# A change to a kernel

A Trainium2 kernel in raw Bass. Each change is traced through the code before it is run; then its result is given, and at the end why.

## The inputs

From the reference program:

~~~python
D_MODEL = 1024
BATCH = 1
SEQ = 256
DEPTH = 2
HEAD_DIM = 64
ROPE_THETA = 500000.0
ROT_DIM = HEAD_DIM // 4
GRID_W = 64
EPS = 1e-6
NEG_INF = -1e30
QBLK = 128
A_HEADS = 3 * D_MODEL // (4 * HEAD_DIM)
A_WIDTH = A_HEADS * HEAD_DIM
A_PATTERNS = ((128, 1), (512, 4), (2048, 16))
B_GROUP_DIM = 64
B_GROUPS = D_MODEL // (4 * B_GROUP_DIM)
B_WIDTH = B_GROUPS * B_GROUP_DIM
B_CHUNK = 128
EVEN_IN = 3 * A_WIDTH + 2 * B_WIDTH
C_HEADS = D_MODEL // (2 * HEAD_DIM)
C_Q_RANK = D_MODEL // 4
C_KV_RANK = D_MODEL // 8
C_NOPE = HEAD_DIM
C_ROPE = HEAD_DIM // 2
C_V = HEAD_DIM
D_HEADS = D_MODEL // (2 * HEAD_DIM)
D_KV_HEADS = 2
D_GROUP = D_HEADS // D_KV_HEADS
D_THETA = 10000.0
ODD_IN = C_Q_RANK + C_KV_RANK + C_ROPE + (D_HEADS + 2 * D_KV_HEADS) * HEAD_DIM
N_EXPERTS = 16
EC_FACTOR = 2
EXPERT_FF = 512
N_Q_HEADS = 8
N_KV_HEADS = 2
GROUP = N_Q_HEADS // N_KV_HEADS
WINDOW = 128
ATTN_BLOCK = WINDOW
Q_WIDTH = N_Q_HEADS * HEAD_DIM
KV_WIDTH = N_KV_HEADS * HEAD_DIM
def setup_inputs(seed=0):
    out = dict(first_inputs(seed))
    for name, value in second_inputs(seed + 1).items():
        if name != "x":
            out[name + "_2"] = value
    return out
def setup_inputs(seed=0):
    import zlib
    import numpy as np
    out = dict(_drawn_inputs(seed))
    spreads = {}
    factors = {'even_gmlp_norm': 2.966,
     'even_b_spatial': 2.881,
     'odd_cq_norm': 8.0,
     'odd_ckv_norm': 8.0,
     'odd_dq_norm': 8.0,
     'odd_dk_norm': 8.0,
     'norm_ffn1_2': 4.677,
     'norm_mix_2': 3.495,
     'norm_ffn2_2': 5.541,
     'attn_sinks_2': 18.126,
     'conv_ln_g_2': 22.343,
     'conv_ln_b_2': 23.126,
     'gate_a_b_2': 51.319,
     'gate_x_b_2': 33.801,
     'norm_final_2': 22.141,
     'conv_b_b_2': 8.0,
     'lru_conv_b_2': 4.944,
     'rel_bias_2': 3.226}
    for name, (base, spread) in spreads.items():
        noise = np.random.default_rng([zlib.crc32(name.encode()), seed]).standard_normal(out[name].shape)
        drawn = base * np.exp(spread * noise) if base else spread * noise
        out[name] = jnp.asarray(drawn.astype(out[name].dtype))
    for name, factor in factors.items():
        out[name] = (out[name] * factor).astype(out[name].dtype)
    return out
~~~

## The kernel

This version passes the check below. Parts that the changes do not touch are left out, as marked.

~~~python
from contextlib import ExitStack
import concourse.bass as bass
import numpy as np
from concourse import mybir
F32 = mybir.dt.float32
F32R = mybir.dt.float32r
ACT = mybir.ActivationFunctionType
ALU = mybir.AluOpType
AX = mybir.AxisListType
P = 128
T = 256
NT = T // P
D = 1024
KD = D // P
SLOT = 4096
RING = 6
EPS, LN_EPS = 1e-6, 1e-5
OFF = -1e30
E, CAP = 16, 32
GRP = P // CAP
FF = 2816
FT = FF // P
UNITS = 3 * FT
UNIT = SLOT // 4
NEAR = 64
# ... lines 26 to 36 left out
START, N_SLOTS = {}, 0
for _name, _n in STAGES:
    START[_name] = N_SLOTS
# ... lines 40 to 47 left out
    at, out = 0, {}
# ... lines 49 to 55 left out
def build(nc, stream, ahead, params, consts, buckets, final_rows, x_in, out):
    ctx = ExitStack()
    with ctx:
        def sb(name, shape, dt=F32):
            return ctx.enter_context(nc.sbuf_tensor(name, shape, dt))
        def sem(name):
            return ctx.enter_context(nc.semaphore(name))
        ring = sb("ring", [P, RING, SLOT])
# ... lines 64 to 73 left out
        work_base = nc.sbuf_base
        work = sb("work", [P, 14848])
        stat = sb("stat", [P, 256])
        kept_base = nc.sbuf_base
        kept_slot = sb("kept_slot", [P, SLOT])
        bank = [ctx.enter_context(nc.psum_tensor(f"bank{i}", [P, 512], F32)) for i in range(8)]
# ... lines 80 to 84 left out
        ident, flip = cc("ident"), cc("flip")
        gains = pc("gains").rearrange("p (n k) -> p n k", k=KD)
        W = work
        def region(at, shape):
            n = int(np.prod(shape))
            ap = W[:, at:at + n]
            if len(shape) == 2:
                return ap.rearrange("p (a b) -> p a b", a=shape[0])
# ... lines 93 to 105 stand in the diff
        rec_left = part("rec_left", work_base, 2048, [KD, T])
        TMP = 14848 - 3072
        PROBS = {"a": region(8704, (3, 2, NT * T)), "c": region(9728, (3, 2, NT * T)), "s": region(TMP, (3, 2, NT * T))}
        PROBS_T = {"a": region(11776, (2, 2 * NT * T)), "s": region(9728, (2, 2 * NT * T)), "c": cat}
        const_in = sem("const_in")
# ... lines 111 to 116 stand in the diff
        x_ready = sem("x_ready")
        x_half = sem("x_half")
        x_part = sem("x_part")
        tail_done = sem("tail_done")
# ... lines 121 to 142 left out
        probsT_done = sem("probsT_done")
        heads_done = sem("heads_done")
        norm_done = sem("norm_done")
        cat_hi, cat_low = sem("cat_hi"), sem("cat_low")
# ... lines 147 to 152 stand in the diff
        hcur_out = [sem("hcur_out_act"), sem("hcur_out_dve")]
        expert_gu = sem("expert_gu")
        expert_silu = sem("expert_silu")
        expert_act = sem("expert_act")
# ... lines 157 to 196 left out
        def slot(n):
            return ring[:, n % RING, :]
        def loaded(eng, n):
            eng.wait_ge(slot_in[n % RING], 16 * (n // RING + 1))
        def used(eng, n):
            eng.wait_ge(slot_used[n % RING], n // RING + 1)
        def release(ins, n):
            ins.then_inc(slot_used[n % RING], 1)
        dve_steps = [0]
        def step(eng, ins):
            ins.then_inc(dve_step, 1)
            dve_steps[0] += 1
            eng.wait_ge(dve_step, dve_steps[0])
# ... lines 210 to 298 left out
        gate_r = region(0, (KD, T))
        pad_r = region(2048, (KD, T + LW - 1))
        pad_rf = W[:, 2048:2048 + KD * (T + LW - 1)]
        rec = region(4120, (KD, T))
        dec = region(6168, (KD, T))
        inp = region(8216, (KD, T))
        tnh = region(10264, (KD, T))
        spare = pad_rf[:, 0:2048].rearrange("p (a b) -> p a b", a=KD)
        pick = region(8192, (NT, 512))
        pickg = region(9216, (NT, 512))
        putT = region(10240, (GRP, T))
# ... lines 310 to 317 stand in the diff
        pick_g = region(14336, (NT, P))
        aff = region(14592, (NT, E))
        posT = region(14624, (NT, E))
        top8 = W[0:E, 14656:14664]
        ahead_buf = [region(0, (SLOT,)), region(SLOT, (SLOT,)),
# ... lines 323 to 328 stand in the diff
        up_f = region(5120, (2, T))
        TURNS, TURN_AT = [], {}
        for name, groups in (("n0", raw_groups()), ("a", A_GROUPS), ("cat_a", gated_group()), ("n1", route_groups(1)),
                             ("n2", raw_groups()), ("c1", C1_GROUPS), ("c2", C2_GROUPS), ("c3", C3_GROUPS),
# ... lines 333 to 339 left out
        for name, (first, end) in TURN_AT.items():
# ... lines 341 to 356 left out
        def turn_evac(eng, which, name, lo=0, hi=None):
# ... lines 358 to 378 left out
        def split_evac(eng, which, name, j):
# ... lines 380 to 385 left out
            for kk in range(2):
                k = 2 * j + kk
                src = split_bank(name, g)[:, kk * T:(kk + 1) * T]
                if name in NEAR_TURNS:
                    high, low = near(near_hi, k), near(near_lo, k)
                else:
                    high, low = hT_hi[:, k, :], left_lo[:, k, :]
# ... lines 393 to 438 left out
        def split_high(act, name, u, it=0):
# ... lines 440 to 442 left out
            elif u % 4 == 0 or (name == "a_in" and u == 3):
                act.wait_ge(slot_in[n % RING], 16 * (n // RING + 1) + 16 * it)
# ... lines 445 to 447 left out
        def split_low(v, name, u, it=0):
            n = START[name] + u // 4
            v.wait_ge(hi_done, UNIT_BASE[name] + u + 1 + PASS_UNITS * it)
            low = nc.vector.tensor_tensor(low_buf(name, u), raw_unit(name, u), high_buf(name, u).bitcast(F32),
                                          ALU.subtract)
            low.then_inc(slot_used[n % RING] if slot_end(name, u) else lo_done, 1)
        def high_ready(pe, name, u, it=0):
            pe.wait_ge(hi_done, UNIT_BASE[name] + u + 1 + PASS_UNITS * it)
        def low_ready(pe, name, u, it=0):
            n = START[name] + u // 4
            if slot_end(name, u):
                pe.wait_ge(slot_used[n % RING], n // RING + 1 + it)
            else:
                pe.wait_ge(lo_done, LOW_BASE[name] + low_count(name, u) + (PASS_UNITS - RING) * it)
        PROJ, PROJ_AT = [], {}
# ... lines 463 to 472 left out
        def plain(n, width, last=True):
# ... lines 474 to 520 left out
        def split_proj_pe(pe, name, after=None, rows_done=None):
# ... lines 522 to 524 left out
            for m in range(first, end):
# ... lines 526 to 529 left out
                if m in LAST_ADDS and name in TAILS and name != "r_out":
                    for t in range(NT):
                        for j in range(4):
                            u = 4 * (m - first) + j
                            high = high_buf(name, u).rearrange("p (k c) -> p k c", k=2)
                            low = low_buf(name, u).rearrange("p (k c) -> p k c", k=2)
                            high_ready(pe, name, u)
                            low_ready(pe, name, u)
                            for kk in range(2):
                                for left, right in ((left_hi, high), (left_lo, high), (left_hi, low)):
                                    mm = nc.tensor.matmul(proj_bank(m, t)[:, 0:width],
# ... lines 541 to 543 left out
                                                          skip_group_check=True)
# ... lines 545 to 551 left out
                for j in range(4):
                    u = 4 * (m - first) + j
                    high = high_buf(name, u).rearrange("p (k c) -> p k c", k=2)
# ... lines 555 to 583 left out
        def split_proj(eng, which, name, dst=None, midway=None, after=None, among=None, evac=None, factor=None):
# ... lines 585 to 689 left out
        SS, MS, RS = 64, 68, 70
# ... lines 691 to 740 left out
            nc.gpsimd.tensor_tensor(stat[:, dst:dst + w], stat[:, src:src + w], cc("half")[:, 0:w],
                                    ALU.pow).then_inc(power_out, 1)
# ... lines 743 to 822 left out
        ZX, ZZ, ZM, ZR = 80, 84, 88, 104
# ... lines 824 to 854 left out
        def row_stats_act(act, name):
            p = RAW[name]
            for i in range(2):
                t, cols = HALVES[i]
                quarter_ready(act, p, i)
                nc.scalar.activation(W[:, 13824 + 512 * i:14336 + 512 * i], x[:, t, cols], ACT.Square, scale=D ** -0.5,
                                     accum_out=stat[:, SS + i:SS + i + 1]).then_inc(sq_act, 1)
# ... lines 862 to 896 left out
        def double_norm_act(act):
            def square(i):
                t, cols = HALVES[i]
                quarter_ready(act, 4, i)
                nc.scalar.activation(x_sq[i], x[:, t, cols], ACT.Square, scale=D ** -0.5,
                                     accum_out=stat[:, ZX + i:ZX + i + 1]).then_inc(sq_act, 1)
# ... lines 903 to 966 left out
        band = cc("band")
# ... lines 968 to 1006 left out
        def weigh_pe(pe, name, i):
            g, heads = PAIR_AT[name] + i, HEADS[name][2 * i:2 * i + 2]
            ge(pe, cat_low, g - 1)
            for s in range(NT):
                for hh in range(2):
# ... lines 1012 to 1014 left out
                    mm = nc.tensor.matmul(bank[2 + g % 2][64 * hh:64 * hh + 64, 0:T], heads[hh][2](s),
                                          PROBS_T[name][:, g % 2, at:at + T], start=(s == 0), stop=(s == NT - 1),
                                          skip_group_check=True)
# ... lines 1018 to 1035 left out
        def exp_act(act, name, i):
# ... lines 1037 to 1039 left out
            for hh, head in enumerate(heads):
                for t in range(NT):
# ... lines 1042 to 1044 left out
                    last = nc.scalar.activation(row, src, ACT.Exp, bias=top[:, c:c + 1], scale=1.0 if masked else head[3],
                                                accum_out=sums[:, c:c + 1])
# ... lines 1047 to 1109 left out
        def heads_lo_dve(v, name, i):
            g = PAIR_AT[name] + i
            v.wait_ge(cat_hi, g + 1)
            nc.vector.tensor_tensor(cat_lo[:, i, :], bank[2 + g % 2][:, 0:T], hT_hi[:, i, :].bitcast(F32),
                                    ALU.subtract).then_inc(cat_low, 1)
# ... lines 1115 to 1134 left out
        def rope(v, items, half, signal=None, at=TMP, scratch=W):
# ... lines 1136 to 1161 left out
        def a_mix_dve(v):
# ... lines 1163 to 1193 left out
            def after(c):
                if c == 1:
                    gate_norm()
                elif c == 2:
                    gate_scale()
                elif c == 3:
                    rotate()
                    gate_product()
                elif c == 4:
# ... lines 1203 to 1208 stand in the diff
            def after(c):
                if c == 0:
                    act.wait_ge(proj_free[0], freed(A_IN, 0))
                    act.wait_ge(proj_free[1], freed(A_IN, 1))
                    nc.scalar.activation(uA[:, :, A_Z:A_QK], uA[:, :, A_Z:A_QK], ACT.Gelu_apprx_tanh).then_inc(gelu_done, 1)
                elif c == 4:
# ... lines 1215 to 1384 left out
        iota = cc("iota")
# ... lines 1386 to 1396 left out
        rank_bank = [[bank[5 + 2 * t - PROJ_AT[name][0] % 2] for t in range(NT)] for name in ("a_out", "c_out")]
# ... lines 1398 to 1403 left out
        def moe_pe(pe, l, n0):
# ... lines 1405 to 1407 left out
            def logit(k, t):
                return nc.tensor.matmul(route_bank[l][t][:, 0:E], route_T[:, k, t * P:(t + 1) * P],
                                        router[:, l, k, :], start=(k == 0), stop=(k == KD - 1), skip_group_check=True)
# ... lines 1411 to 1417 left out
            for t in range(NT):
                for k in range(4, KD):
                    if t:
                        pe.wait_ge(*TURN_DONE[turns + k // 2])
                    else:
                        pe.wait_ge(row_out[(turns + k // 2) % 2], l + 1)
# ... lines 1424 to 1439 stand in the diff
                    for gg in range(2):
                        for t in range(NT):
                            mm = nc.tensor.transpose(bank[b][:, gg * T + t * P:gg * T + (t + 1) * P],
                                                     pickg[:, t, (2 * b + gg) * P:(2 * b + gg + 1) * P], ident)
                    mm.then_inc(route_pe, 1)
            def group(g, first, final=False):
                seen = 4 * l + g
                later = 0 if first else 32 * (g - 1)
                for e in range(GRP):
                    na, nb, nd = moe_slots(n0, e, first)
                    def weights(i, n):
                        if n is None:
                            b = HELD.index((e, i))
                            pe.wait_ge(ahead_in[b], 16 * AHEAD_LOADS[b] * (l + 1))
                            return ahead_buf[b]
                        pe.wait_ge(slot_in[n % RING], 16 * (n // RING + 1) + later)
                        return slot(n)
# ... lines 1457 to 1461 left out
                    for half, n in enumerate((na, nb)):
                        if e == 0:
                            pe.wait_ge(hcur_out[half], 4 * l + 1 + g)
                        w = weights(half, n).rearrange("p (k m c) -> p k m c", k=4, m=2)
                        for kk in range(4):
                            for j in range(4):
                                mm = nc.tensor.matmul(bank[4 + e % 2][32 * j:32 * j + 32, 0:256],
                                                      hcur[:, 4 * half + kk, e * CAP:(e + 1) * CAP],
                                                      w[:, kk, :, j * P:(j + 1) * P],
                                                      start=(half == 0 and kk == 0), stop=(half == 1 and kk == 3),
                                                      skip_group_check=True)
                        if half == 0:
# ... lines 1474 to 1476 left out
                    ahead_gather = e == GRP - 1 and not final
                    if ahead_gather:
                        pe.wait_ge(picked, 3 * l + g + 1)
                        gather_pe(pe, 0)
                    pe.wait_ge(expert_act, 4 * seen + e + 1)
                    nc.tensor.transpose(bank[6][:, 0:P], act_e[:, e % 2, :], ident).then_inc(expert_turned, 1)
# ... lines 1483 to 1493 stand in the diff
                                                  w[:, j, i * 256:(i + 1) * 256], start=(j == 0), stop=(j == 3),
                                                  skip_group_check=True)
# ... lines 1496 to 1501 stand in the diff
                    pe.wait_ge(route_act, a + 2)
                    pe.wait_ge(route_dve, d + 6)
                else:
# ... lines 1505 to 1507 left out
                for i in range(4):
                    half, t = divmod(i, 2)
                    mm = nc.tensor.matmul(bank[2 * t + half][:, :], pcur[:, t * P:(t + 1) * P],
                                          ybuf[:, half * 512:(half + 1) * 512], start=first, stop=True,
                                          skip_group_check=True)
# ... lines 1513 to 1523 left out
        def moe_act(act, l, n0):
            q = 1 if l == 0 else 3
            s, d = 5 * l, 6 * l
            act.wait_ge(route_dve, d + 1)
# ... lines 1528 to 1532 left out
            def others():
                act.wait_ge(route_pe, s + 4)
                nc.scalar.activation(pcur, bank[0][:, 0:T], ACT.Copy)
                nc.scalar.activation(putT[:, 1, :], bank[0][:, T:2 * T], ACT.Copy).then_inc(route_act, 1)
            def group(g, first, final=False):
                seen = 4 * l + g
                for e in range(GRP):
                    nd = moe_slots(n0, e, first)[2]
# ... lines 1541 to 1548 left out
                    else:
                        act.wait_ge(slot_used[nd % RING], nd // RING + 1 + (0 if first else 2 * (g - 1)))
# ... lines 1551 to 1563 left out
        def hcur_dve(v, l, q, g=0):
            v.wait_ge(gathered, 8 * l + 2 + 2 * g)
            for k in range(4, KD):
                last = nc.vector.tensor_scalar(hcur[:, k, :], bank[5][:, (k - 4) * P:(k - 3) * P], gains[:, q, k:k + 1],
                                               None, ALU.mult)
            last.then_inc(hcur_out[1], 1)
        def moe_dve(v, l, n0):
            q = 1 if l == 0 else 3
            s, a = 5 * l, 2 * l
            v.wait_ge(route_pe, s + 1)
            for t in range(NT):
                last = nc.vector.tensor_reduce(stat[:, 72 + t:73 + t], route_bank[l][t][:, 0:E], AX.X, ALU.max, negate=True)
            step(v, last)
            nc.vector.tensor_tensor(stat[:, 72:74], stat[:, 72:74], stat[:, RS:RS + NT], ALU.mult).then_inc(route_dve, 1)
            v.wait_ge(route_act, a + 1)
# ... lines 1579 to 1620 stand in the diff
                                      bank[1][:, :]).then_inc(route_dve, 1)
            def group(g, first, final=False):
                seen = 4 * l + g
                for e in range(GRP):
                    nd = moe_slots(n0, e, first)[2]
# ... lines 1626 to 1630 left out
                    if e == GRP - 1 and not final:
                        hcur_dve(v, l, q, g + 1)
                    if e == 0:
                        v.wait_ge(scattered, seen + 1)
                    if nd is None:
                        v.wait_ge(ahead_used, AHEAD * l + HELD.index((e, 2)) + 1)
                    else:
                        v.wait_ge(slot_used[nd % RING], nd // RING + 1 + (0 if first else 2 * (g - 1)))
                    for i in range(2, 4):
# ... lines 1640 to 1645 stand in the diff
            with v.Fori(1, E // GRP - 1) as g:
                group(g, False)
            group(E // GRP - 1, False, True)
            for i in range(4):
# ... lines 1650 to 1657 left out
        def moe_pool(pool, l):
            pool.wait_ge(route_act, 2 * l + 2)
            pool.wait_ge(route_dve, 6 * l + 6)
            with pool.Fori(1, E // GRP) as g:
                pool.wait_ge(gathered, 8 * l + 2 * g)
                for t in range(NT):
                    copy = nc.gpsimd.tensor_copy(pick_g[:, t, :], W[:, bass.ds(g * P + 8192 + 512 * t, P)])
                copy.then_inc(picked, 1)
                pool.wait_ge(scattered, 4 * l + g + 1)
# ... lines 1667 to 1672 stand in the diff
            base, name = FT * i, f"ffn{i}"
            turns, first = FFN_TURNS[name], TURN_AT[FFN_TURNS[name]][0]
            def parts(u):
                return (half(name, u).rearrange("p (k c) -> p k c", k=KD) for half in (high_buf, low_buf))
            def hidden(f, u, which, it):
                out = hidden_bank(f, which)[:, 0:T]
                high, low = parts(u)
                high_ready(pe, name, u, it)
                for k in range(KD):
                    nc.tensor.matmul(out, high[:, k, :], near(near_hi, k), start=(k == 0), stop=False)
                    nc.tensor.matmul(out, high[:, k, :], near(near_lo, k), start=False, stop=False)
# ... lines 1684 to 1726 left out
            def gate_up(f, it=0):
                if f >= 2:
                    pe.wait_ge(ffn_act, base + f - 1 + PASS * it)
                hidden(f, gate_unit(f), 0, it)
                if f == 1 and name == "ffn0":
                    scale_turn_pe(pe, turns)
                hidden(f, up_unit(f), 1, it)
            def down(f, it=0):
                u = down_unit(f)
                high, low = high_buf(name, u), low_buf(name, u)
                high_ready(pe, name, u, it)
                pe.wait_ge(ffn_act, base + f + 1 + PASS * it)
                if f == FT - 1:
# ... lines 1740 to 1763 stand in the diff
                scale_turn_pe(pe, turns)
            gate_up(1)
            down(0)
            with pe.Fori(0, 2) as it:
                for f in range(2, 2 + PASS):
                    gate_up(f, it)
                    down(f - 1, it)
            for f in range(2 + 2 * PASS, FT):
                gate_up(f)
                down(f - 1)
            down(FT - 1)
        def ffn_act_engine(act, i):
            base, name = FT * i, f"ffn{i}"
            def silu(f, it=0):
                act.wait_ge(ffn_scaled, 2 * (base + f) + 1 + 2 * PASS * it)
# ... lines 1779 to 1799 left out
        def ffn_dve(v, i):
            base, name = FT * i, f"ffn{i}"
# ... lines 1802 to 1806 left out
            def product(f, it=0):
                if f >= 2:
                    v.wait_ge(unit_used, UNIT_BASE[name] + down_unit(f - 2) + 1 + PASS_UNITS * it)
                v.wait_ge(ffn_scaled, 2 * (base + f + 1) + 2 * PASS * it)
                v.wait_ge(ffn_silu, base + f + 1 + PASS * it)
                gate, up = silu_f[:, f % 2, :], up_f[:, f % 2, :]
                nc.vector.tensor_tensor(act_f[:, f % 2, :], gate, up, ALU.mult).then_inc(ffn_product, 1)
                nc.vector.tensor_tensor(act_hi[:, f % 2, :], gate, up, ALU.mult).then_inc(ffn_product, 1)
                v.wait_ge(ffn_product, 2 * (base + f + 1) + 2 * PASS * it)
                nc.vector.tensor_tensor(act_lo[:, f % 2, :], act_f[:, f % 2, :], act_hi[:, f % 2, :].bitcast(F32),
                                        ALU.subtract).then_inc(ffn_act, 1)
# ... lines 1818 to 1853 left out
        OPS = [(c, j) for c in range(4) for j in range(KW + 1)]
        odd_s = kept_slot[:, 0:4 * T].rearrange("p (c t) -> p c t", c=4)
        def s_mix_pe(pe):
            n0 = START["s_in"]
            places = [(n0, 0, P), (n0, 2 * P, 3 * P), (n0 + 1, 0, P), (n0 + 1, 2 * P, 3 * P)]
# ... lines 1859 to 1895 left out
            for u, (c, j) in enumerate(MIXED_UNITS):
                high = high_buf("s_out", u).rearrange("p (k c) -> p k c", k=2)
                low = low_buf("s_out", u).rearrange("p (k c) -> p k c", k=2)
# ... lines 1899 to 1907 left out
                if (c, j) == MIXED_UNITS[-1]:
                    low_ready(pe, "s_out", u)
                    for t in range(NT):
                        for kk in range(2):
                            for left, right in ((hT_hi, high), (cat_lo, high), (hT_hi, low)):
                                mm = nc.tensor.matmul(proj_bank(first + c, t)[:, :], left[:, 2 * j + kk, t * P:(t + 1) * P],
                                                      right[:, kk, :], start=False, stop=(kk == 1 and right is low),
                                                      skip_group_check=True)
# ... lines 1916 to 1920 left out
                for kk in range(2):
                    for t in range(NT):
                        for left in (hT_hi, cat_lo):
                            nc.tensor.matmul(proj_bank(first + c, t)[:, :], left[:, 2 * j + kk, t * P:(t + 1) * P],
                                             high[:, kk, :], start=(j == 0 and kk == 0 and left is hT_hi), stop=False,
                                             skip_group_check=True)
# ... lines 1927 to 2050 left out
        def conv_low(v, j):
            g = TURN_AT["cat_s"][0] + j - 2
            v.wait_ge(turn_hi, TURN_DONE[g][1])
            nc.vector.tensor_tensor(cat_lo[:, 2 * j:2 * j + 2, :], silu_s[:, 2 * j - 4:2 * j - 2, :],
                                    hT_hi[:, 2 * j:2 * j + 2, :].bitcast(F32), ALU.subtract).then_inc(turn_lo, 1)
# ... lines 2056 to 2058 left out
        def r_mix_pe(pe):
            turns = TURN_AT["n8"][0]
            def halves(g):
                for i in range(2):
                    u, out = 2 * g + i, bank[(g + 4) % 8][:, i * T:(i + 1) * T]
                    high = high_buf("r_in", u).rearrange("p (k c) -> p k c", k=KD)
                    low = low_buf("r_in", u).rearrange("p (k c) -> p k c", k=KD)
# ... lines 2066 to 2156 left out
        def r_mix_dve(v):
# ... lines 2158 to 2180 left out
            base = len(OPS) - 1
            for g in range(4):
                split_low(v, "r_in", 2 * g + 3)
                v.wait_ge(rec_in, g + 1)
                for i in range(2 * LW):
# ... lines 2186 to 2190 left out
                    else:
                        v.wait_ge(tap_done, base + 2 * (LW - 1) * g + i - 1)
# ... lines 2193 to 2219 left out
            def output_low(j):
                two = slice(2 * j, 2 * j + 2)
                v.wait_ge(rec_hi, j + 1)
                nc.vector.tensor_tensor(cat_lo[:, two, :], tnh[:, two, :], rec_left[:, two, :].bitcast(F32),
                                        ALU.subtract).then_inc(rec_lo, 1)
# ... lines 2225 to 2241 left out
        def _(sp):
            first, early = PCOL["gains"][1], CCOL["eps"][1]
            sp.dma_start(con[:, 0:early], consts[:, 0:early]).then_inc(const_in, 16)
            sp.dma_start(par[:, 0:first], params[:, 0:first]).then_inc(const_in, 16)
            for t in range(NT):
                sp.dma_start(x[:, t, :], x_in[t * P:(t + 1) * P, :]).then_inc(x_loaded[t], 16)
            for u in range(4):
                sp.dma_start(ring[:, 0, u * UNIT:(u + 1) * UNIT], stream[0, :, u * UNIT:(u + 1) * UNIT])\
                  .then_inc(first_in[u] if u < 3 else slot_in[0], 16)
            for s in range(1, RING):
                if s == 2:
                    sp.dma_start(con[:, early:], consts[:, early:]).then_inc(params_in, 16)
                    sp.dma_start(par[:, first:], params[:, first:]).then_inc(params_in, 16)
                sp.dma_start(ring[:, s, :], stream[s, :, :]).then_inc(slot_in[s], 16)
            def refill(n):
                sp.wait_ge(slot_used[n % RING], n // RING)
                sp.dma_start(ring[:, n % RING, :], stream[n, :, :]).then_inc(slot_in[n % RING], 16)
            def refills(first, end):
                aligned = -(-first // RING) * RING
                for n in range(first, min(aligned, end)):
                    refill(n)
                if aligned // RING < end // RING:
                    with sp.Fori(aligned // RING, end // RING) as r:
                        for s in range(RING):
                            sp.wait_ge(slot_used[s], r)
                            sp.dma_start(ring[:, s, :], stream[bass.ds(r * RING + s, 1), :, :]
                                         .rearrange("a p n -> (a p) n")).then_inc(slot_in[s], 16)
                for n in range(max(aligned, end // RING * RING), end):
                    refill(n)
            def ahead_part(l, i, first, end):
                sp.dma_start(ahead_buf[i][:, first:end], ahead[AHEAD * l + i, :, first:end]).then_inc(ahead_in[i], 16)
            def load_early(l):
                name = "c" if l else "a"
                if l:
                    sp.wait_ge(ahead_used, AHEAD * l)
                ahead_part(l, 3, SLOT // 2, SLOT)
                sp.wait_ge(heads_done, PAIR_AT[name] + PAIRS[name])
                ahead_part(l, 0, 0, SLOT)
                ahead_part(l, 1, 0, EARLY_COLS)
            def load_ahead(l):
                sp.wait_ge(x_ready, l + 1)
                ahead_part(l, 1, EARLY_COLS, SLOT)
                ahead_part(l, 2, 0, SLOT)
                sp.wait_ge(route_pe, 5 * l + 1)
                ahead_part(l, 3, 0, SLOT // 2)
            def load_kept(l):
# ... lines 2288 to 2293 stand in the diff
            refills(RING + 2, START["moe0"] + 4)
# ... lines 2295 to 2307 stand in the diff
            sp.wait_ge(stored, 16 * NT)
        @block.scalar
        def _(act):
            def norm(p, q):
# ... lines 2312 to 2317 left out
            moe_act(act, 0, START["moe0"])
# ... lines 2319 to 2399 left out
def rope_table(pos, width, theta):
    half = width // 2
# ... lines 2402 to 2405 left out
def constant_columns():
# ... lines 2407 to 2415 left out
    band = np.where(count > 0, np.log(np.maximum(count, 1)), OFF).astype(np.float32)
    parts = {
        "ident": np.eye(P), "flip": np.eye(P)[::-1], "band": tiles(band * 8),
        "ropeA": table([rope_table(pos, 16, 500000.0)]), "ropeC": table([rope_table(pos, 32, 500000.0)]),
        "ropeD": table([rope_table(pos // 64, 32, 10000.0), rope_table(pos % 64, 32, 10000.0)]),
        "iota": np.tile(np.arange(1, CAP + 1), (P, 1)), "half": np.full((P, 24), -0.5), "eps": np.full((P, 8), EPS),
# ... lines 2422 to 2460 left out
        w, at = s[n].reshape(P, KD, 512), 0
# ... lines 2462 to 2522 left out
def kernel(**inputs):
# ... lines 2524 to 2526 left out
    stream, ahead = weight_stream(i)
# ... lines 2528 to 2539 left out
~~~

## The check

Each version is built for the chip and then run in the instruction-level simulator with its race detector on. The run must end, and the outputs must be finite and agree with the reference within bounds. A version can fail by a data race, a semaphore race, a deadlock, NaN or inf, wrong values, a read of memory that it has not written, or a refusal by the build. The simulator fills memory that was never written with NaN and refuses most reads of bytes that still belong to an earlier tile.

## Change 1, to the kernel above

~~~diff
--- before.py
+++ after.py
@@ -93,13 +93,13 @@
             if len(shape) == 3:
                 return ap.rearrange("p (a b c) -> p a b c", a=shape[0], b=shape[1])
             return ap
-        def part(name, base, at, shape):
-            return nc.alloc_sbuf_tensor_at(name, [P] + shape, F32R, offset=base + 4 * at)
+        def part(name, base, at, shape, past=0):
+            return nc.alloc_sbuf_tensor_at(name, [P] + shape, F32R, offset=base + 4 * at + past)
         hT_hi = part("hT_hi", hT_base, 0, [KD, T])
         norm_lo, cat_lo = part("norm_lo", cat_base, 0, [KD, T]), part("cat_lo", xn_base, 0, [KD, T])
         near_both = nc.alloc_sbuf_tensor_at("near_both", [P, 2, KD, T], F32R, offset=hT_base - NEAR)
         near_lo, near_hi = near_both[:, 0, :, :], near_both[:, 1, :, :]
-        act_hi, act_lo = part("act_hi", work_base, 3072, [2, T]), part("act_lo", work_base, 3584, [2, T])
+        act_hi, act_lo = (part(name, work_base, at, [2, T], NEAR) for name, at in (("act_hi", 3072), ("act_lo", 3584)))
         unit_hi, unit_lo = part("unit_hi", work_base, 5632, [SPLIT, UNIT]), part("unit_lo", work_base, 9728, [SPLIT, UNIT])
         rec_units = [[part(f"rec_unit{b}_{i}", base, at + i * UNIT, [UNIT]) for i in range(2)]
                      for b, (base, at) in enumerate(((kept_base, 0), (kept_base, 2 * UNIT), (work_base, 12352)))]
@@ -111,6 +111,7 @@
         params_in = sem("params_in")
         x_loaded = [sem("x0_loaded"), sem("x1_loaded")]
         first_in = [sem(f"first{u}_in") for u in range(3)]
+        down_in = [sem(f"down{j}_in") for j in range(3)]
         row_power_in = sem("row_power_in")
         slot_in = [sem(f"slot_in{i}") for i in range(RING)]
         slot_used = [sem(f"slot_used{i}") for i in range(RING)]
@@ -147,6 +148,7 @@
         row_turned, row_out = sem("row_turned"), [sem("row_out_act"), sem("row_out_dve")]
         route_pe, route_act, route_dve = sem("route_pe"), sem("route_act"), sem("route_dve")
         picked, staged = sem("picked"), sem("staged")
+        rank_turned = sem("rank_turned")
         ahead_in = [sem(f"ahead_in{i}") for i in range(AHEAD)]
         ahead_used = sem("ahead_used")
         gathered = sem("gathered")
@@ -310,8 +312,11 @@
         hcur = region(11264, (KD, P))
         pcur = region(12288, (T,))
         ybuf = region(12544, (D,))
-        scan_a, scan_b, chosen, placed = (W[0:E, 12544 + T * i:12544 + T * (i + 1)] for i in range(4))
-        ones = W[0:E, 13568:13568 + T]
+        scan_a, scan_b, chosen, placed = (W[0:E, 10240 + T * i:10240 + T * (i + 1)] for i in range(4))
+        ones = W[0:E, 12288:12288 + T]
+        above = [region(8192 + T * i, (T,)) for i in range(NT * GRP)]
+        rank = stat[:, 232:240].rearrange("p (t e) -> p t e", t=NT)
+        TIE = 2.0 ** -120
         silu_e = region(13568, (2, P))
         act_e = region(13824, (2, P))
         actT_e = region(14080, (2, P))
@@ -323,6 +328,7 @@
                      nc.alloc_sbuf_tensor_at("ahead2", [P, SLOT], F32, offset=xn_base),
                      nc.alloc_sbuf_tensor_at("ahead3", [P, SLOT], F32, offset=cat_base), kept_slot]
         AHEAD_LOADS = (1, 2, 1, 2, 1)
+        LAST_DOWN = [START["c_in"] - 1, START["ffn0"] - 1]
         EARLY_COLS = 1536
         silu_f = region(2048, (2, T))
         act_f = region(2560, (2, T))
@@ -1203,6 +1209,12 @@
                     turn_evac(v, 1, "a")
             split_proj(v, 1, "a_in", a_in_dst(1), after=after, factor=lambda eng: row_stats_dve(eng, "n0"))
             attend_dve(v, "a", divided=lambda: split_evac(v, 1, "cat_a", 3))
+            nc.vector.memset(band[:, 0:P], -TIE)
+            step(v, nc.vector.memset(band[:, 2 * P:3 * P], 1.0))
+            step(v, nc.vector.tensor_tensor_scan(band[:, P:2 * P], band[:, 2 * P:3 * P], ident, 0.0, ALU.mult, ALU.add))
+            nc.vector.memset(band[:, 2 * P:3 * P], 0.0)
+            step(v, nc.vector.tensor_tensor(band[:, P:2 * P], band[:, P:2 * P], ident, ALU.subtract))
+            step(v, nc.vector.tensor_scalar(band[:, P:2 * P], band[:, P:2 * P], TIE, -TIE, ALU.mult, ALU.add))
             split_proj(v, 1, "a_out")
             residual_add(v, "a_out", lambda: turn_evac(v, 1, "n1", 0, 2))
         def a_mix_act(act):
@@ -1424,16 +1436,21 @@
                     mm = logit(k, t)
             mm.then_inc(route_pe, 1)
             pe.wait_ge(route_dve, d + 2)
+            for e in range(GRP):
+                for t in range(NT):
+                    mm = nc.tensor.transpose(bank[e][:, t * P:(t + 1) * P], aff[:, t, e:e + 1].to_broadcast([P, P]), ident)
+                mm.then_inc(rank_turned, 1)
             for t in range(NT):
-                mm = nc.tensor.transpose(rank_bank[l][0][0:E, t * P:(t + 1) * P], aff[:, t, :], ident)
+                mm = nc.tensor.transpose(rank_bank[l][1][0:E, t * P:(t + 1) * P], aff[:, t, :], ident)
             mm.then_inc(route_pe, 1)
             pe.wait_ge(route_dve, d + 3)
-            for t in range(NT):
-                mm = nc.tensor.transpose(rank_bank[l][1][:, t * E:(t + 1) * E], placed[:, t * P:(t + 1) * P], ident[0:E, 0:E])
-            mm.then_inc(route_pe, 1)
-            pe.wait_ge(route_dve, d + 4)
             gather_pe(pe, 0)
             gather_pe(pe, 1)
+            def places():
+                pe.wait_ge(route_dve, d + 4)
+                for t in range(NT):
+                    mm = nc.tensor.transpose(bank[2][:, t * E:(t + 1) * E], placed[:, t * P:(t + 1) * P], ident[0:E, 0:E])
+                mm.then_inc(route_pe, 1)
             def others():
                 pe.wait_ge(route_dve, d + 5)
                 for b in range(2):
@@ -1483,11 +1500,19 @@
                     if ahead_gather:
                         gather_pe(pe, 1)
                     pe.wait_ge(expert_actT, 4 * seen + e + 1)
-                    w = weights(2, nd).rearrange("p (j c) -> p j c", j=4)
+                    by_piece = final and e == GRP - 1
+                    if by_piece:
+                        w = slot(nd).rearrange("p (j c) -> p j c", j=4)
+                    else:
+                        w = weights(2, nd).rearrange("p (j c) -> p j c", j=4)
                     if e >= 1:
                         pe.wait_ge(y_out[0], 4 * seen + e)
                         pe.wait_ge(y_out[1], 4 * seen + e)
                     for j in range(4):
+                        if by_piece and j < 3:
+                            pe.wait_ge(down_in[j], 16 * (l + 1))
+                        elif by_piece:
+                            weights(2, nd)
                         for i in range(4):
                             mm = nc.tensor.matmul(bank[7][32 * i:32 * i + 32, 0:256],
                                                   actT_e[:, e % 2, j * CAP:(j + 1) * CAP],
@@ -1496,6 +1521,8 @@
                             if j == 0 and i == 0:
                                 spent(mm, nb)
                     spent(mm, nd)
+                    if first and e == 0:
+                        places()
                     if first and e == 1:
                         others()
                 if first:
@@ -1579,42 +1606,48 @@
             step(v, nc.vector.reciprocal(stat[:, 76:78], stat[:, 74:76]))
             nc.vector.tensor_tensor(aff, aff, stat[:, 76:78].unsqueeze(2).to_broadcast([P, NT, E]),
                                     ALU.mult).then_inc(route_dve, 1)
+            def picked_rows(places, first, end):
+                for t in range(NT):
+                    last = nc.vector.tensor_tensor(pick[:, t, first * CAP:end * CAP].rearrange("p (e c) -> p e c", c=CAP),
+                                                   iota.unsqueeze(1).to_broadcast([P, end - first, CAP]),
+                                                   places[:, t, first:end].unsqueeze(2).to_broadcast([P, end - first, CAP]),
+                                                   ALU.is_equal)
+                return last
+            for e in range(GRP):
+                v.wait_ge(rank_turned, GRP * l + e + 1)
+                for t in range(NT):
+                    last = nc.vector.scalar_tensor_tensor(above[NT * e + t], bank[e][:, 0:T], aff[:, t, e:e + 1],
+                                                          band[:, P - t * P:P - t * P + T], ALU.subtract, ALU.is_gt,
+                                                          accum_out=rank[:, t, e:e + 1])
+            step(v, last)
+            step(v, picked_rows(rank, 0, GRP))
+            for t in range(NT):
+                last = nc.vector.tensor_scalar(pick_g[:, t, :], pick[:, t, 0:P], stat[:, RS + t:RS + t + 1], None, ALU.mult)
+            last.then_inc(route_dve, 1)
             v.wait_ge(route_pe, s + 2)
             nc.vector.memset(ones, 1.0)
-            step(v, nc.vector.tensor_copy(scan_a, rank_bank[l][0][0:E, 0:T]))
+            step(v, nc.vector.tensor_copy(scan_a, rank_bank[l][1][0:E, 0:T]))
             src, dst = scan_a, scan_b
             for _ in range(CAP // 8):
                 step(v, nc.vector.max(top8, src))
                 step(v, nc.vector.match_replace(dst, top8, src, -1.0))
                 src, dst = dst, src
+            hcur_dve(v, l, q)
             step(v, nc.vector.tensor_scalar(chosen, src, -1.0, None, ALU.is_equal))
             step(v, nc.vector.tensor_tensor_scan(dst, ones, chosen, 0.0, ALU.mult, ALU.add))
             nc.vector.tensor_tensor(placed, dst, chosen, ALU.mult).then_inc(route_dve, 1)
-            v.wait_ge(route_pe, s + 3)
-            def picked(places, first, end):
-                for t in range(NT):
-                    last = nc.vector.tensor_tensor(pick[:, t, first * CAP:end * CAP].rearrange("p (e c) -> p e c", c=CAP),
-                                                   iota.unsqueeze(1).to_broadcast([P, end - first, CAP]),
-                                                   places(t)[:, first:end].unsqueeze(2).to_broadcast([P, end - first, CAP]),
-                                                   ALU.is_equal)
-                return last
-            last = picked(lambda t: rank_bank[l][1][:, t * E:(t + 1) * E], 0, GRP)
-            step(v, last)
-            for t in range(NT):
-                last = nc.vector.tensor_scalar(pick_g[:, t, :], pick[:, t, 0:P], stat[:, RS + t:RS + t + 1], None, ALU.mult)
-            last.then_inc(route_dve, 1)
-            step(v, nc.vector.tensor_copy(posT.rearrange("p t e -> p (t e)"), rank_bank[l][1][:, 0:NT * E]))
-            step(v, picked(lambda t: posT[:, t, :], GRP, E))
-            hcur_dve(v, l, q)
-            v.wait_ge(route_dve, 6 * l + 4)
-            for t in range(NT):
-                last = nc.vector.tensor_tensor(pickg[:, t, :].rearrange("p (e c) -> p e c", e=E),
-                                               pick[:, t, :].rearrange("p (e c) -> p e c", e=E),
-                                               aff[:, t, :].unsqueeze(2).to_broadcast([P, E, CAP]), ALU.mult)
-            last.then_inc(route_dve, 1)
-            v.wait_ge(route_dve, 6 * l + 5)
-            for t in range(NT):
-                nc.vector.tensor_scalar(pick[:, t, P:], pick[:, t, P:], stat[:, RS + t:RS + t + 1], None, ALU.mult)
+            def places():
+                v.wait_ge(route_pe, s + 3)
+                step(v, nc.vector.tensor_copy(posT.rearrange("p t e -> p (t e)"), bank[2][:, 0:NT * E]))
+                step(v, picked_rows(posT, GRP, E))
+                for t in range(NT):
+                    last = nc.vector.tensor_tensor(pickg[:, t, :].rearrange("p (e c) -> p e c", e=E),
+                                                   pick[:, t, :].rearrange("p (e c) -> p e c", e=E),
+                                                   aff[:, t, :].unsqueeze(2).to_broadcast([P, E, CAP]), ALU.mult)
+                last.then_inc(route_dve, 1)
+                v.wait_ge(route_dve, 6 * l + 5)
+                for t in range(NT):
+                    nc.vector.tensor_scalar(pick[:, t, P:], pick[:, t, P:], stat[:, RS + t:RS + t + 1], None, ALU.mult)
             def others():
                 v.wait_ge(route_pe, s + 5)
                 nc.vector.tensor_copy(putT[:, 2:4, :].rearrange("p a b -> p (a b)"),
@@ -1640,6 +1673,8 @@
                         last = nc.vector.tensor_copy(ybuf[32 * e:32 * e + 32, i * 256:(i + 1) * 256],
                                                      bank[7][32 * i:32 * i + 32, 0:256])
                     last.then_inc(y_out[1], 1)
+                    if first and e == 0:
+                        places()
                     if first and e == 1:
                         others()
             group(0, True)
@@ -1667,6 +1702,7 @@
                 nc.gpsimd.tensor_copy(pcur, W[:, bass.ds(g * T + 10240, T)]).then_inc(staged, 1)
         NEXT_FFN = {"ffn1": "ffn2", "ffn2": "r_in"}
         FFN_TURNS = {"ffn0": "n4", "ffn1": "n6", "ffn2": "n7", "ffn3": "n9"}
+        DOWN = 256
         def hidden_bank(f, which):
             return bank[5 - f % 2 + 2 * which]
         def ffn_pe(pe, i):
@@ -1740,24 +1776,27 @@
                     low_ready(pe, name, u, it)
                     for i, (t, cols) in enumerate(FFN_ORDER[name]):
                         for left, right in ((act_hi, high), (act_lo, high), (act_hi, low)):
-                            mm = nc.tensor.matmul(bank[2 * t + cols.start // 512][:, :], left[:, f % 2, t * P:(t + 1) * P],
-                                                  right[:, cols], start=False, stop=(right is low), skip_group_check=True)
+                            for c in range(0, 512, DOWN):
+                                mm = nc.tensor.matmul(bank[2 * t + cols.start // 512][:, c:c + DOWN],
+                                                      left[:, f % 2, t * P:(t + 1) * P],
+                                                      right[:, cols.start + c:cols.start + c + DOWN], start=False,
+                                                      stop=(right is low), skip_group_check=True)
                         mm.then_inc(unit_used if i == 3 else tail_done, 1)
                         if name == "ffn1" and i >= 2:
                             raw_turn_pe(pe, "n7", i - 2)
                     return
-                for j in range(4):
-                    t, half = j // 2, j % 2
-                    for left in (act_hi, act_lo):
-                        nc.tensor.matmul(bank[j][:, :], left[:, f % 2, t * P:(t + 1) * P],
-                                         high[:, half * 512:(half + 1) * 512],
-                                         start=(f == 0 and left is act_hi), stop=False, skip_group_check=True)
+                def piece(left, right, c, t, first):
+                    return nc.tensor.matmul(bank[2 * t + c // 512][:, c % 512:c % 512 + DOWN],
+                                            left[:, f % 2, t * P:(t + 1) * P], right[:, c:c + DOWN],
+                                            start=first and c % 512 == 0, stop=False, skip_group_check=True)
+                for t in range(NT):
+                    for c in range(0, D, DOWN):
+                        for left in (act_hi, act_lo):
+                            piece(left, high, c, t, f == 0 and left is act_hi)
                 low_ready(pe, name, u, it)
-                for j in range(4):
-                    t, half = j // 2, j % 2
-                    mm = nc.tensor.matmul(bank[j][:, :], act_hi[:, f % 2, t * P:(t + 1) * P],
-                                          low[:, half * 512:(half + 1) * 512], start=False,
-                                          stop=False, skip_group_check=True)
+                for t in range(NT):
+                    for c in range(0, D, DOWN):
+                        mm = piece(act_hi, low, c, t, False)
                 mm.then_inc(unit_used, 1)
             first_hidden()
             if name != "ffn0":
@@ -2288,6 +2327,11 @@
                 if l:
                     sp.wait_ge(ahead_used, AHEAD * l)
                 sp.dma_start(kept_slot[:, :], ahead[AHEAD * l + AHEAD - 1, :, :]).then_inc(ahead_in[AHEAD - 1], 16)
+            def refill_last(n):
+                sp.wait_ge(slot_used[n % RING], n // RING)
+                for j in range(4):
+                    sp.dma_start(ring[:, n % RING, j * D:(j + 1) * D], stream[n, :, j * D:(j + 1) * D])\
+                      .then_inc(down_in[j] if j < 3 else slot_in[n % RING], 16)
             marks = [START["moe0"] + RING, START["moe1"] + RING]
             refills(RING, RING + 2)
             load_kept(0)
@@ -2295,13 +2339,17 @@
             load_early(0)
             refills(START["moe0"] + 4, marks[0])
             load_ahead(0)
-            refills(marks[0], START["moe1"] + 1)
+            refills(marks[0], LAST_DOWN[0])
+            refill_last(LAST_DOWN[0])
+            refills(LAST_DOWN[0] + 1, START["moe1"] + 1)
             load_kept(1)
             refills(START["moe1"] + 1, START["moe1"] + 4)
             load_early(1)
             refills(START["moe1"] + 4, marks[1])
             load_ahead(1)
-            refills(marks[1], N_SLOTS)
+            refills(marks[1], LAST_DOWN[1])
+            refill_last(LAST_DOWN[1])
+            refills(LAST_DOWN[1] + 1, N_SLOTS)
             for t, (signal, value) in enumerate(((x_half, 1), (x_ready, 10))):
                 sp.wait_ge(signal, value)
                 sp.dma_start(out[t * P:(t + 1) * P, :], x[:, t, :]).then_inc(stored, 16)
~~~

### Trace

1. Hunks in order.
- `part` gains `past`; `act_hi` and `act_lo` move 64 bytes up.
- New semaphores `down_in[0..2]` and `rank_turned`.
- Scan buffers move from W 12544 to 10240..11263, and `ones` from 13568 to 12288..12543. `above` is 8192..10239, `rank` is stat 232:240, `TIE` is 2^-120. `LAST_DOWN` names two slots.
- `band` columns 0:384 are rewritten after attention "a".
- MoE on PE: broadcast transposes into banks 0..3, the rank transpose into `rank_bank[l][1]`, `places()` into bank 2 after expert 0, and by-piece waits on the last down slot.
- MoE on DVE: ranks by counting, an earlier `hcur_dve`, and a deferred `places()`.
- FFN down: 256-column pieces.
- SP: `refill_last` in four pieces.

2. The 64-byte shift. `act_hi` covers words 3088..3599 and `act_lo` 3600..4111. The printed FFN neighbours are `act_f` at 2560..3071 and `up_f` at 5120. Words 4096..4111 also belong to `ahead_buf[1]`, whose loads for l=0 and l=1 both precede their MoE. `LAST_DOWN[1] = START["ffn0"] - 1` puts ffn0 after moe1, so no load meets `act_lo`. One other tenant of 4096..5119, `x_sq`, is in lines left out.

3. Does the band rewrite give the right thresholds? The scan multiplies by ones and adds ident along the free axis, so row p becomes 1 for s>=p. Minus ident leaves 1 for s>p. Times TIE minus TIE gives 0 for s>p and -TIE for s<=p. Columns 0:128 are -TIE and 256:384 are 0. For t=0 the slice is 128:384: own tile, then the later tile at 0. For t=1 the slice is 0:256: the earlier tile at -TIE, then own tile. A token counts itself (0 > -TIE), all greater ones, and equal earlier ones. The rank therefore starts at 1, as `iota` does, with ties going to the lower index.

4. Order of those writes. The first memset has no step of its own, but the DVE queue is in order and the next memset has one. Each dependent read follows a `step`, including the memset to 0.0 of the columns the scan read. Last readers of the mask lie in attention "a", before this point on DVE. Any PE or ACT reads of it would be in lines left out. The counts come from `A_PATTERNS`-like data, so only "a" should need it.

5. Equality needs the transposed `aff` to be bit-exact. The skill's TensorE transpose is a matmul with identity in transpose mode, and by the PSUM page it writes the input dtype uncast. The operand has a free step of 0, leaving the partition dimension alone. The output is [128,128] per t, 256 columns in one bank. The scalar op reads one PSUM tensor, one SBUF tensor and an SBUF scalar, all from partition 0: legal under the PSUM page's one-tensor limit. Subtract then is_gt matches step 3. That `accum_out` sums the result is not printed; the form is taken as a sum.

6. Banks 0..3 under new writes. PE waits `route_dve, d + 2`, which DVE signals after `route_act, a+1`, so both engines have finished with the routing banks. The logits had waited for every turn's evacuation. DVE waits `rank_turned` 4l+e+1 before bank e: 1..4 for l=0, 5..8 for l=1. PE meanwhile writes a different bank, and then bank 6 or 7 (5+2 minus parity). Gathers need d+3, signalled after all eight count ops.

7. W overlaps. `above` covers `pick` and `pickg`; the step after the last count precedes `picked_rows`. `pick_g` sits at 14336, clear. Scan buffers alias `putT` 0..3. ACT writes `putT[1]` and `pcur` (the new home of `ones`) after route_pe s+4, which PE reaches only after d+5, past every scan. DVE writes `putT[2:4]` after s+5, when PE has read `placed`. `hcur` is 11264..12287, between the scans and `ones`, disjoint from both. Older PE operands in the unit buffers are finished once `rank_turned` fires, as matmuls complete in order.

8. Counts. route_dve: 72:74 scaled (1), aff (2), `pick_g` (3), `placed` (4), `pickg` (5), others (6). That is six, matching the stride. route_pe: logits, rank, places, others b=0 and b=1, making five. Nothing between shifts s+4 or s+5.

9. Deadlock check. DVE `hcur_dve` waits `gathered` 8l+2; PE issues both gathers after d+3, which DVE has already signalled. PE expert 0 needs `hcur_out`, then runs its down, then `places()` waits d+4, which DVE reaches with no further PE help. DVE finishes y of expert 0 and then waits s+3, which PE issues there. PE expert 1's down needs y_out[1] at 1, already given. PE `others` waits d+5, from DVE `places()`. No cycle.

10. Could bank 2 clash in `places()`? Its DVE count reads ended before d+3. The scatter into bank 2 waits d+6, after the posT copy, and begins with `start=first`. The removed wait on route_dve 6l+4 guarded gathers against nothing `pickg` now touches: PE reads `pick_g`. The copy to posT and `picked_rows` both have steps, but the last `picked_rows` step covers both t. The final scaling of `pick` waits d+5, and Pool waits d+6. Closed.

11. Slot meaning changes for experts 0..3: rank order instead of token order. `pickg`, `putT` and the gather all derive from the same `pick`, so the scatter undoes the same permutation. Both choices take 32 tokens.

12. The last down slot. Group 3 uses nd for g=1 with later=64, four ring rounds or 24 slots, so the ring slot is the same. SP writes columns jD:(j+1)D; PE reads `w[:, j, ...]` with 1024 columns each. Pieces 0..2 wait `down_in[j]` at 16(l+1), one load per layer each. Piece 3 waits `slot_in`, raised 16 by that piece alone, keeping the later totals. One DMA is in flight per semaphore, as the DMA page asks. The refill ranges n, n, n+1 leave no gap. That c_in follows moe0 directly rests on `STAGES`, left out.

13. FFN pieces at f=0. c=0 with `act_hi` starts and clears the bank's bits; c=256 has start False and overwrites cleared columns; `act_lo` then adds. c=512 and c=768 repeat this in the next bank. The PSUM page's one-start-per-bank rule is kept. In the tail, `mm` is the last piece, so the signal covers both halves.

14. Weighing. No fault follows from the printed lines. The riskiest access is the scan buffers and `ones` under `putT` and `pcur`, closed by `act.wait_ge(route_pe, s + 4)` and PE's `pe.wait_ge(route_dve, d + 5)`. Remaining doubt is the accumulation form, unseen users of stat 232:240 and of band, and words 4096..4111. The forecast is a pass.

Verdict before the run: it passes the check (chance of passing: 77 in 100).

### Result

The version passed the check. It also gave the right result on a Trainium2 chip.

## Why change 1 passed

A near version failed with a data race:

~~~text
RaceCondition: Single-core race (core 0)
WRITE(work) without proper synchronization with prior op WRITE(work) which is DVE instruction #194, but this WRITE is only synchronized with DVE instructions through #193.
[cut]
~~~

From that version to this one:

~~~diff
--- before.py
+++ after.py
@@ -315,5 +315,5 @@
         scan_a, scan_b, chosen, placed = (W[0:E, 10240 + T * i:10240 + T * (i + 1)] for i in range(4))
         ones = W[0:E, 12288:12288 + T]
-        above = [region(9216 + T * i, (T,)) for i in range(2)]
+        above = [region(8192 + T * i, (T,)) for i in range(NT * GRP)]
         rank = stat[:, 232:240].rearrange("p (t e) -> p t e", t=NT)
         TIE = 2.0 ** -120
@@ -1617,5 +1617,5 @@
                 v.wait_ge(rank_turned, GRP * l + e + 1)
                 for t in range(NT):
-                    last = nc.vector.scalar_tensor_tensor(above[t], bank[e][:, 0:T], aff[:, t, e:e + 1],
+                    last = nc.vector.scalar_tensor_tensor(above[NT * e + t], bank[e][:, 0:T], aff[:, t, e:e + 1],
                                                           band[:, P - t * P:P - t * P + T], ALU.subtract, ALU.is_gt,
                                                           accum_out=rank[:, t, e:e + 1])
~~~

Each of the eight counting instructions has to write a full elementwise result, although only its `accum_out` in `rank` is used later. No `step` stands between them. The only waits are `v.wait_ge(rank_turned, GRP * l + e + 1)`, and these follow PE's transposes, not the previous DVE instruction.

The scratch is safe because each of the eight writes has its own place. `region(8192 + T * i, (T,)) for i in range(NT * GRP)` gives eight disjoint 256-word regions, 8192 to 10239, and `above[NT * e + t]` takes indices 0 to 7 once each per layer. `step(v, last)` then stands before `picked_rows` writes `pick`, which lies over the first four.

The near version had two regions, indexed `above[t]`. Expert 1's write at t=0 hit expert 0's with nothing between that the checker counts as ordering. Its message reports WRITE(work) against WRITE(work) of DVE #194, with synchronization only through #193. Likely #193 is the `aff` product, which PE waited for before the transposes behind `rank_turned`, and #194 is the first count; the message does not name the second write.

The deciding rule comes from the message: a second DVE write to the same bytes needs a wait that shows the first complete, or an explicit drain, even in one queue. What the near version does on a chip was not run.

The trace in hindsight. The forecast was right, but no step closed the main risk. Step 7 came nearest, with "the step after the last count precedes `picked_rows`"; it never asked whether the eight unsynchronised counts overwrite one another. Step 14 named the scan buffers as riskiest instead.

Step 10 is false in "the removed wait on route_dve 6l+4 guarded gathers": it was a DVE wait on DVE's own increment, raised after the `pick_g` scaling.

The pass settles the `accum_out` form, `stat` 232:240, the `band` rewrite and words 4096 to 4111 for this run. Steps 2, 4 and 12 rested partly on left-out lines, and the limit of `band` to attention "a" was a guess.

To carry over. When a loop of DVE instructions keeps only `accum_out`, check the discarded elementwise output too: give each write its own bytes, or put a completion wait between two writes to the same bytes.
